# A change to a kernel

A Trainium2 kernel in raw Bass. Each change is traced through the code before it is run; then its result is given, and at the end why.

## The inputs

From the reference program:

~~~python
D_MODEL = 1024
BATCH = 1
SEQ = 512
DEPTH = 1
CHUNK = 64
NORM_EPS = 1e-6
N_HEADS_A = 4
HEAD_DIM_A = 128
KEY_DIM_A = N_HEADS_A * HEAD_DIM_A
VAL_DIM_A = N_HEADS_A * HEAD_DIM_A
CONV_WIDTH = 4
CONV_DIM = 2 * KEY_DIM_A + VAL_DIM_A
N_Q_HEADS_B = 8
N_KV_HEADS_B = 2
GQA_GROUP = N_Q_HEADS_B // N_KV_HEADS_B
HEAD_DIM_B = 64
Q_DIM_B = N_Q_HEADS_B * HEAD_DIM_B
KV_DIM_B = N_KV_HEADS_B * HEAD_DIM_B
WINDOW = 128
WINDOW_CHUNKS = WINDOW // CHUNK
IN_PROJ_WIDTHS = (CONV_DIM, VAL_DIM_A, N_HEADS_A, N_HEADS_A, Q_DIM_B, KV_DIM_B, KV_DIM_B, D_MODEL, D_MODEL)
IN_PROJ_DIM = sum(IN_PROJ_WIDTHS)
N_EXPERT_GROUPS = 4
EXPERTS_PER_GROUP = 4
N_EXPERTS = N_EXPERT_GROUPS * EXPERTS_PER_GROUP
TOP_K_IN_GROUP = 2
D_FF_EXPERT = 256
kernel_name = "hybrid_deltanet_swa_hmoe_block"
_drawn_inputs = setup_inputs
def setup_inputs(seed: int = 0) -> dict:
    key = jax.random.key(seed)
    ks = jax.random.split(key, 20)
    f32 = jnp.float32
    L = DEPTH
    def dense(k, shape, fan_in):
        return jax.random.normal(k, shape, f32) * fan_in ** -0.5
    def gain(k, shape):
        return 1.0 + 0.02 * jax.random.normal(k, shape, f32)
    dt = jnp.exp(jax.random.uniform(ks[5], (L, N_HEADS_A), f32, jnp.log(1e-3), jnp.log(1e-1)))
    return {
        "x": jax.random.normal(ks[0], (BATCH, SEQ, D_MODEL), f32),
        "norm_mix_w": gain(ks[1], (L, D_MODEL)),
        "w_in": dense(ks[2], (L, D_MODEL, IN_PROJ_DIM), D_MODEL),
        "conv_w": dense(ks[3], (L, CONV_WIDTH, CONV_DIM), CONV_WIDTH),
        "a_log": jnp.log(jax.random.uniform(ks[4], (L, N_HEADS_A), f32, 1.0, 16.0)),
        "dt_bias": dt + jnp.log(-jnp.expm1(-dt)),
        "delta_norm_w": gain(ks[6], (L, HEAD_DIM_A)),
        "sinks": 0.5 * jax.random.normal(ks[7], (L, N_Q_HEADS_B), f32),
        "w_out_a": dense(ks[8], (L, VAL_DIM_A, D_MODEL), VAL_DIM_A),
        "w_out_b": dense(ks[9], (L, Q_DIM_B, D_MODEL), Q_DIM_B),
        "w_out": dense(ks[10], (L, D_MODEL, D_MODEL), D_MODEL),
        "norm_ffn_w": gain(ks[11], (L, D_MODEL)),
        "w_router_group": dense(ks[12], (L, D_MODEL, N_EXPERT_GROUPS), D_MODEL),
        "b_router_group": 0.01 * jax.random.normal(ks[13], (L, N_EXPERT_GROUPS), f32),
        "w_router_expert": dense(ks[14], (L, D_MODEL, N_EXPERTS), D_MODEL),
        "b_router_expert": 0.01 * jax.random.normal(ks[15], (L, N_EXPERTS), f32),
        "w_gate": dense(ks[16], (L, N_EXPERTS, D_MODEL, D_FF_EXPERT), D_MODEL),
        "w_up": dense(ks[17], (L, N_EXPERTS, D_MODEL, D_FF_EXPERT), D_MODEL),
        "w_down": dense(ks[18], (L, N_EXPERTS, D_FF_EXPERT, D_MODEL), D_FF_EXPERT),
        "norm_final_w": gain(ks[19], (D_MODEL,)),
    }
def setup_inputs(seed=0):
    import zlib
    import numpy as np
    out = dict(_drawn_inputs(seed))
    spreads = {}
    factors = {'norm_mix_w': 2.678,
     'delta_norm_w': 12.297,
     'sinks': 64.0,
     'b_router_group': 54.081,
     'b_router_expert': 38.696,
     'norm_final_w': 8.067,
     'norm_ffn_w': 8.0}
    for name, (base, spread) in spreads.items():
        noise = np.random.default_rng([zlib.crc32(name.encode()), seed]).standard_normal(out[name].shape)
        drawn = base * np.exp(spread * noise) if base else spread * noise
        out[name] = __import__('jax').numpy.asarray(drawn.astype(out[name].dtype))
    for name, factor in factors.items():
        out[name] = (out[name] * factor).astype(out[name].dtype)
    return out
~~~

## The kernel

This version passes the check below. Parts that the changes do not touch are left out, as marked.

~~~python
from contextlib import ExitStack
import numpy as np
import concourse.bass as bass
from concourse import mybir
F32 = mybir.dt.float32
F32R = mybir.dt.float32r
ALU = mybir.AluOpType
ACT = mybir.ActivationFunctionType
AX = mybir.AxisListType
P = 128
D = 1024
S = 512
KT = D // P
TT = S // P
# ... lines 15 to 24 left out
NE = NG * EG
# ... lines 26 to 33 left out
C_GB = C_GA + D
U = 2048
RING = 2
# ... lines 37 to 41 left out
Z_ITEMS = KEYS_A // P
SIDE_ITEMS = 2 * (U_BRANCH - U_SIDE)
CONV_ITEMS = CONV // P
# ... lines 45 to 49 left out
KIND_G, KIND_U, KIND_D = 0, 1, 2
OVER = 2 * S // P - 1
UNITS = NE + OVER
SEQ = [0, 1, 2, 3]
# ... lines 54 to 57 left out
UH = U // 2
# ... lines 59 to 61 left out
def build(nc, a, out):
    ctx = ExitStack()
    cursor = [16512]
    def at(name, shape, dt, offset):
        return nc.alloc_sbuf_tensor_at(name, shape, dt, offset=offset)
# ... lines 67 to 72 left out
    with ctx:
        def sem(name):
            return ctx.enter_context(nc.semaphore(name))
        raw = [new(f"w_raw{i}", [P, U]) for i in range(RING)]
        whi = [new(f"w_hi{i}", [P, U], F32R) for i in range(RING)]
        wlo = [new(f"w_lo{i}", [P, U], F32R) for i in range(RING)]
        r_g = region(4 * 3 * 4 * S)
        r_h = region(4 * 2 * KT * S)
        h_hi = at("h_hi", [P, KT, S], F32R, r_h)
        h_lo = at("h_lo", [P, KT, S], F32R, r_h + 4 * KT * S)
        m_hi = at("merged_hi", [P, KT, S], F32R, r_h)
        m_lo = at("merged_lo", [P, KT, S], F32R, r_h + 4 * KT * S)
# ... lines 85 to 93 left out
        r_x = region(4 * TT * D)
        x = at("x_T", [P, TT, D], F32, r_x)
        gt = [at(f"gates_F{j}", [P, 4, S], F32, o) for j, o in enumerate((r_x, r_x + 8192, r_g + 16384, r_g))]
        r_o = region(4 * TT * D + 64)
        ob_hi = at("oB_hi", [P, 4, S], F32R, r_o)
        ob_lo = at("oB_lo", [P, 4, S], F32R, r_o + 4 * 4 * S)
        y = at("y_T", [P, TT, D], F32, r_x)
# ... lines 101 to 103 left out
        front = [at(f"row_sums{i}", [P, HA, P], F32, o) for i, o in enumerate((r_o + 8256, r_o + 10304, r_tmp, r_tmp + 2048))]
        dec_l = [at(f"decay_to_earlier{i}", [P, HA, P], F32, r_o + 12352 + 2048 * i) for i in range(2)]
        sq_kq = at("square_kq_T", [P, HA, P], F32, r_tmp + 12288)
        junk = at("square_junk", [P, D], F32, r_tmp)
        junk_f = at("square_junk_final", [P, D], F32, r_main)
# ... lines 109 to 123 left out
        pb = [at(f"probs{i}", [P, GRP, 2 * P], F32, o) for i, o in enumerate((r_x + 6144, r_tmp))]
# ... lines 125 to 139 left out
        ffn_raw = 16512
        eraw = [at(f"ew_raw{i}", [P, UH], F32, (r_g if i < 6 else r_b) + 4096 * (i % 6)) for i in range(EXPERT_RING)]
        gu_at = (r_main, ffn_raw)
        gu_hi = [at(f"gate_up_hi{i}", [P, 2, KT, FF], F32R, gu_at[i]) for i in range(2)]
        gu_lo = [at(f"gate_up_lo{i}", [P, 2, KT, FF], F32R, gu_at[i] + 16384) for i in range(2)]
        dn_hi = at("down_hi", [P, 2, D], F32R, ffn_raw + 32768)
# ... lines 146 to 152 stand in the diff
        xg = [at(f"unit_tokens{i}", [P, D], F32, r_h + 4096 * i) for i in range(2)]
        ot = [at(f"unit_out{i}", [P, D], F32, r_h + 8192 + 4096 * i) for i in range(2)]
        xs_hi = [at(f"unit_in_hi{i}", [P, KT, P], F32R, r_h + 16384 + 8192 * i) for i in range(2)]
        xs_lo = [at(f"unit_in_lo{i}", [P, KT, P], F32R, r_h + 20480 + 8192 * i) for i in range(2)]
        eg = at("gate_silu", [P, FF], F32, r_b + 8192)
        ea = [at(f"hidden_T{i}", [P, FF], F32, r_b + 9216 + 1024 * i) for i in range(2)]
        ea_hi = at("hidden_hi", [P, 2, P], F32R, r_tmp + 12288)
        ea_lo = at("hidden_lo", [P, 2, P], F32R, r_tmp + 13312)
        nfin = at("norm_final_b", [P, D], F32, r_tmp + 4096)
        nffn = at("norm_ffn_b", [P, D], F32, r_tmp + 8192)
        pair = [at(f"expert_rows{k}", [P, TT, D], F32, r_main + 16384 * k) for k in range(2)]
        out_t = at("out_T", [P, TT, D], F32, ffn_raw)
# ... lines 165 to 194 left out
        assert rt_at[0] <= r_o + 4 * TT * D + 64, rt_at[0] - r_o
# ... lines 196 to 202 left out
        invT = [at(f"inv_T{i}", [P, HA, P], F32, o) for i, o in enumerate((r_tmp + 12288, room))]
        mxs, nmx, esk, sms, den = ([at(f"{n_}{i}", [P, GRP], F32, room + 2048 + 64 * q + 32 * i) for i in range(2)]
                                   for q, n_ in enumerate(("score_max", "score_max_neg", "sink_term", "prob_sum", "prob_norm")))
        cols = new("small_cols", [P, 65])
        ssq = new("sum_squares", [P, TT])
        rst = new("rms_factor", [P, TT])
# ... lines 209 to 227 left out
        before = new("earlier_tokens", [P, P])
# ... lines 229 to 241 left out
        ridx = new("row_index", [P, UNITS + 1, 2], I32)
# ... lines 243 to 245 left out
        ps = [ctx.enter_context(nc.psum_tensor(f"bank{i}", [P, S], F32)) for i in range(8)]
        x_in = [sem(f"x_in{t}") for t in range(TT)]
        small_in = sem("small_in")
        raw_in = [sem(f"raw_in{i}") for i in range(RING)]
# ... lines 250 to 252 left out
        hi_done, lo_done = sem("w_hi_done"), sem("w_lo_done")
# ... lines 254 to 285 left out
        rows_out = sem("ffn_rows_out")
# ... lines 287 to 289 left out
        ot_out = [sem(f"unit_rows_out{i}") for i in range(2)]
# ... lines 291 to 293 left out
        xt_ps, xs_hi_done, xs_lo_done = sem("unit_in_ps"), sem("unit_in_hi_done"), sem("unit_in_lo_done")
        gu_ps, gsilu, hid_done, hidt_ps = sem("gate_up_ps"), sem("gate_silu_done"), sem("hidden_done"), sem("hidden_F_ps")
        hid_hi, hid_lo, dn_ps, ot_done = sem("hidden_hi_done"), sem("hidden_lo_done"), sem("down_ps"), sem("unit_out_done")
        pair_in = [sem(f"expert_rows_in{t}") for t in range(TT)]
        tok_added = sem("y_added")
        pool_set = sem("gpsimd_set")
        IDENT_SET, CONSTS, DIST_SET, ROUTE_CONSTS, ZERO_SET, SUB_DONE = range(1, 7)
        choice_step = sem("choice_step")
        GD_IN, ED_IN, SEL_DONE, EXPERTS_KNOWN = range(1, 5)
# ... lines 303 to 308 stand in the diff
            if u < 6:
                c0 = P * CONV_ORDER[2 * u]
                return [(r, w_in[:, :, c0:c0 + 256])]
            if u < 8:
                q = w_in[:, :, C_QB:C_QB + HB * DB].rearrange("p k (g j c) -> p k j g c", g=KVB, j=GRP)
                return [(r[:, :, 128 * i + 64 * g:128 * i + 64 * g + 64], q[:, :, 2 * (u - 6) + i, g, :])
                        for i in range(2) for g in range(KVB)]
            if u < U_BRANCH:
# ... lines 317 to 319 left out
                elif v < 2:
# ... lines 321 to 329 left out
            return [(raw[u % RING][:, :].rearrange("p (k n) -> p k n", k=4),
# ... lines 331 to 333 left out
        def raw_value(u):
            return 16 * sum(unit_dmas(v) for v in range(u % RING, u + 1, RING))
# ... lines 336 to 348 left out
        def code_units(b):
            if b < EARLY:
                return ((0, 1), (1, 3), (4, 4), (8, 4), (12, 4))[b]
            return NE + 2 * (b - EARLY), min(2, UNITS - NE - 2 * (b - EARLY))
# ... lines 353 to 359 left out
        def out_count(n_, kh, t=TT - 1):
            return (TT + 1) * n_ + (t + 2 if kh else 1)
        def wait_used(eng, v):
            if v < U_SIDE:
                eng.wait_ge(proj_ps, 2 * (v + 1))
            elif v < U_BRANCH:
                eng.wait_ge(side_ps, 2 * (v - U_SIDE + 1))
            elif v < U_OUT:
# ... lines 368 to 371 left out
        for c in range(3 * UNITS):
            if c < 4:
                owner = c // 2
            elif c >= 3 * UNITS - 2:
                owner = c - 2 * UNITS
            else:
                owner = ((c + 2) // 3, (c - 5) // 3, c // 3)[(c + 2) % 3]
            for half in range(2):
                n = 2 * c + half
                LOADS.append((owner, n % EXPERT_RING))
        LOADS = [sum(1 for o, r in LOADS[:i + 1] if r == LOADS[i][1] and (SEQ[o] < NE) == (SEQ[LOADS[i][0]] < NE))
                 for i in range(len(LOADS))]
        def down_home(u):
# ... lines 385 to 390 stand in the diff
            if kind == KIND_G:
                c = 3 * u - 2 if u > 1 else 2 * u
            elif kind == KIND_U:
                c = 3 * u if u > 1 else 2 * u + 1
            else:
                c = 3 * u + 5 if u < UNITS - 2 else 3 * UNITS - (UNITS - u)
# ... lines 397 to 400 left out
        h_rows = nc.dram_tensor("ffn_rows", (S, D), F32)
        o_rows = nc.dram_tensor("expert_rows_hbm", (2 * S, D), F32)
# ... lines 403 to 407 left out
        kv_ = lambda r: r[:, :].rearrange("p (k n) -> p k n", k=KT)
# ... lines 409 to 420 left out
        @block.sync
        def _(sp):
            for t in range(TT):
                sp.dma_start(x[:, t, :], a["x"][0, t * P:(t + 1) * P, :]).then_inc(x_in[t], 16)
            for u in range(UNITS_PRE):
                if u >= RING:
# ... lines 427 to 432 stand in the diff
                    for b in range(P // BLOCK):
                        bs = slice(BLOCK * b, BLOCK * (b + 1))
                        sp.dma_start(low_hbm[TT * HA * b:TT * HA * (b + 1), :].rearrange("c (i j) -> i c j", i=BLOCK),
                                     low[bs, :, :, bs].rearrange("p t h j -> p (t h) j")).then_inc(scratch_out, 16)
                    sp.wait_ge(scratch_out, 16 * (TT + P // BLOCK))
                    for half in range(2):
                        sp.dma_start(sub_l[64 * half:64 * half + 64, :, :].rearrange("p i j -> p (i j)"),
                                     low_hbm[:, :]).then_inc(low_in, 16)
                if u == U_SIDE + 3:
                    sp.wait_ge(pool_set, SUB_DONE)
                    for half in range(2):
                        for b in range(P // BLOCK):
                            c0 = BLOCK * b + HALF * half
                            p0 = 64 * half + TT * HA * b
                            sp.dma_start(inv_hbm[BLOCK * b:BLOCK * (b + 1), :, c0:c0 + HALF].rearrange("i c n -> c i n"),
                                         sub_x[p0:p0 + TT * HA, :, :]).then_inc(scratch_out, 16)
                    sp.wait_ge(scratch_out, 16 * (TT + 3 * (P // BLOCK)))
                    sp.wait_ge(front_done, TT)
                    sp.dma_start(inv[:, :, :, :].rearrange("p t h c -> p (t h) c"), inv_hbm[:, :, :]).then_inc(inv_in, 16)
                if u == U_SIDE + 4:
                    sp.dma_start(rw_raw[:, :, 0:NG], a["w_router_group"][0].rearrange("(k p) n -> p k n", k=KT)).then_inc(x2_in, 16)
                    sp.dma_start(rw_raw[:, :, NG:], a["w_router_expert"][0].rearrange("(k p) n -> p k n", k=KT)).then_inc(x2_in, 16)
                if u == 1:
                    sp.dma_start(ba_raw[:, :, :], w_in[:, :, C_BA:C_BA + 8]).then_inc(small_in, 16)
                    sp.dma_start(dtb[:, :], a["dt_bias"].to_broadcast([P, HA])).then_inc(small_in, 16)
                    sp.dma_start(alog[:, :], a["a_log"].to_broadcast([P, HA])).then_inc(small_in, 16)
                    sp.dma_start(sinkb[:, :], a["sinks"].to_broadcast([P, HB])).then_inc(small_in, 16)
                    sp.dma_start(brg[:, 0:NG], a["b_router_group"].to_broadcast([P, NG])).then_inc(small_in, 16)
                    sp.dma_start(brg[:, NG:], a["b_router_expert"].to_broadcast([P, NE])).then_inc(small_in, 16)
                    sp.wait_ge(pool_set, ZERO_SET)
                    for t in range(TT):
                        sp.dma_start(inv_hbm[:, HA * t:HA * (t + 1), :],
                                     sub_t[:, :, :].rearrange("p i c -> p (i c)").rearrange("p (h c) -> p h c", h=HA)).then_inc(scratch_out, 16)
            sp.wait_ge(mul_done, 16)
            sp.dma_start(y[:, :, :], a["x"][0].rearrange("(t p) d -> p t d", p=P)).then_inc(x2_in, 16)
            sp.dma_start(nfin[:, :], a["norm_final_w"].rearrange("(o d) -> o d", o=1).to_broadcast([P, D])).then_inc(x2_in, 16)
            sp.dma_start(nffn[:, :], a["norm_ffn_w"].to_broadcast([P, D])).then_inc(x2_in, 16)
            def load(kind, u):
                if SEQ[u] >= NE:
                    return
                for half in range(2):
                    slot, _, count = place(kind, u, half)
                    if count > EXPERT_RING:
                        sp.wait_ge(elo_done, count - EXPERT_RING)
                    src = (w_gate_v, w_up_v, w_down_v)[kind][SEQ[u]]
                    src = src[:, half, :] if kind == KIND_D else src[:, UH * half:UH * (half + 1)]
                    sp.dma_start(eraw[slot][:, :], src).then_inc(eraw_in[slot], 16)
            for u in range(2):
                load(KIND_G, u)
                load(KIND_U, u)
            for t in range(TT):
                if t < TT - 1:
# ... lines 485 to 491 stand in the diff
                load(KIND_U, u + 1)
            load(KIND_D, UNITS - 2)
            load(KIND_D, UNITS - 1)
            sp.wait_ge(ot_out[(UNITS - 2) % 2], 16 * ((UNITS - 2) // 2 + 1))
            sp.wait_ge(ot_out[(UNITS - 1) % 2], 16 * ((UNITS - 1) // 2 + 1))
            sp.wait_ge(gu_ps, UNITS)
            for t in range(TT):
                for k in range(2):
                    sp.dma_start(pair[k][:, t, :], o_rows[S * k + t * P:S * k + (t + 1) * P, :]).then_inc(pair_in[t], 16)
            for t in range(TT):
                sp.wait_ge(fin_done, t + 1)
                sp.dma_start(out[0, t * P:(t + 1) * P, :], out_t[:, t, :]).then_inc(stored, 16)
            sp.wait_ge(stored, 16 * TT)
        @block.gpsimd
        def _(pool):
# ... lines 507 to 553 left out
            for j in range(BLOCK - 1):
# ... lines 555 to 557 left out
                ins = nc.gpsimd.tensor_tensor(sub_x[:, j + 1:, :], sub_x[:, j + 1:, :], sub_t[:, j + 1:, :], ALU.subtract)
# ... lines 559 to 562 left out
            def fetch(u):
# ... lines 564 to 567 left out
                nc.gpsimd.indirect_dma_start(
                    out=xg[u % 2][:, :], out_offset=None, in_=h_rows[:, :],
                    in_offset=bass.IndirectOffsetOnAxis(ap=ridx[:, c, 1:2], axis=0),
                    bounds_check=S - 1, oob_is_err=False).then_inc(xg_in[u % 2], 16)
            def load_extra(kind, u):
                if u >= UNITS or SEQ[u] < NE:
                    return
                x_ = SEQ[u] - NE
                pool.wait_ge(choice_step, EXPERTS_KNOWN)
                for half in range(2):
                    slot, _, count = place(kind, u, half)
                    pool.wait_ge(elo_done, count - EXPERT_RING)
                    c = 2 * (kind == KIND_D) + half
                    nc.gpsimd.indirect_dma_start(
                        out=eraw[slot][:, :], out_offset=None, in_=weight_rows[kind],
# ... lines 583 to 589 stand in the diff
                    bounds_check=2 * S - 1, oob_is_err=False).then_inc(ot_out[u % 2], 16)
            pool.wait_ge(rows_out, 16 * TT)
            for u in range(4):
                fetch(u)
            for u in range(UNITS):
                if u + 4 < UNITS:
                    fetch(u + 4)
# ... lines 597 to 601 left out
        def _(act):
# ... lines 603 to 607 left out
            def split_hi(u):
                act.wait_ge(raw_in[u % RING], raw_value(u))
                if u >= RING:
                    wait_used(act, u - RING)
                act.activation(whi[u % RING][:, :], raw[u % RING][:, :], ACT.Copy).then_inc(hi_done, 1)
            act.dma_start(rows[0:8, :], a["norm_mix_w"][0].rearrange("(k p) -> k p", p=P)).then_inc(rows_in, 16)
            act.dma_start(rows[8:56, :], a["conv_w"][0].rearrange("j (i p) -> (j i) p", p=P)).then_inc(rows_in, 16)
            act.dma_start(rows[56:57, :], a["delta_norm_w"]).then_inc(rows_in, 16)
            act.dma_start(rows[57:65, :], a["norm_ffn_w"][0].rearrange("(k p) -> k p", p=P)).then_inc(rows_in, 16)
            act.wait_ge(fills_set, 1)
            link(act.activation(warm[:, :], epsb[:, :], ACT.Sqrt))
            for t in range(TT):
# ... lines 620 to 629 stand in the diff
            act.wait_ge(small_in, 96)
            act.activation(ba_hi[:, :, :], ba_raw[:, :, :], ACT.Copy).then_inc(ba_hi_done, 1)
            split_hi(1)
            def conv_silu(i):
                act.wait_ge(conv_done, i + 1)
                act.activation(fm[:, CONV_ORDER[i], :], cacc[i % 2][:, :], ACT.Silu).then_inc(silu_done, 1)
            def square_sums(q):
# ... lines 637 to 644 left out
            def decay_exps(t):
                act.wait_ge(dec_in, t + 1)
                act.activation(dec_l[t % 2][:, :, :], dec_l[t % 2][:, :, :], ACT.Exp, scale=-1.0).then_inc(dec_done, 1)
                act.activation(kq[:, t, :, :], kq[:, t, :, :], ACT.Exp).then_inc(dec_done, 1)
                act.activation(front[t][:, :, :], bank4(2 + t % 2), ACT.Exp).then_inc(dec_done, 1)
            for i in range(ITEMS):
                act.wait_ge(proj_ps, i + 1)
                if i < CONV_ITEMS:
# ... lines 653 to 655 left out
                    act.activation(xpad[i % 2][:, 3:3 + S], ps[i % 2][:, :], ACT.Copy).then_inc(proj_evac, 1)
                elif i < 16:
                    act.activation(qb[:, i - 12, :], ps[i % 2][:, :], ACT.Copy).then_inc(proj_evac, 1)
                elif i == 16:
                    act.activation(kb[:, :], ps[i % 2][:, :], ACT.Copy).then_inc(proj_evac, 1)
                else:
                    act.activation(v_f[:, :], ps[i % 2][:, :], ACT.Copy).then_inc(proj_evac, 1)
# ... lines 663 to 666 left out
                if i == 4:
# ... lines 668 to 671 left out
                    link(act.activation(ga3[:, :, :], ga2[:, :, :], ACT.Exp, scale=-1.0))
# ... lines 673 to 683 left out
            act.activation(vb[:, :, :], bank4(4), ACT.Copy).then_inc(vb_done, 1)
            def side_copy(f):
                act.wait_ge(side_ps, f + 1)
                if f < Z_ITEMS:
                    dst = fm[:, CONV_ITEMS + f, :]
                else:
                    dst = gt[(f - Z_ITEMS) // 4][:, (f - Z_ITEMS) % 4, :]
                act.activation(dst, side_bank(f)[:, :], ACT.Copy).then_inc(side_evac, 1)
# ... lines 692 to 700 left out
            for a_ in range(2 * TT):
                m, g = a_ // 2, a_ % 2
                if m:
# ... lines 704 to 706 left out
                    act.activation(pt[:, 0, :, :], bank4(2), ACT.Copy).then_inc(pt_prev, 1)
# ... lines 708 to 710 left out
                act.activation(pt[:, 1, :, :], bank4(3), ACT.Copy).then_inc(pt_cur, 1)
# ... lines 712 to 717 left out
                if g == 1:
                    act.wait_ge(obt_ps, m + 1)
                    act.activation(ob_hi[:, :, m * P:(m + 1) * P], bank4(5), ACT.Copy).then_inc(ob_hi_done, 1)
# ... lines 721 to 730 left out
            def inv_turned(n_):
                act.wait_ge(turn_ps, n_ + 1)
                act.activation(invT[n_ % 2][:, :, :], bank4(2), ACT.Copy).then_inc(turned, 1)
            def low_inv(c):
                act.wait_ge(lx_ps, c + 1)
                act.activation(d_x[:, :, :], bank4(2), ACT.Copy).then_inc(lx_done, 1)
            def gated_hi(m):
                act.wait_ge(oaf_done, m + 1)
                act.activation(oa_hi[:, :, m * P:(m + 1) * P], d_of[:, :, :], ACT.Copy).then_inc(oa_hi_done, 1)
# ... lines 740 to 744 left out
            for m in range(TT):
# ... lines 746 to 750 left out
                act.activation(d_vn[:, :, :], bank4(6), ACT.Copy).then_inc(vn_done, 1)
# ... lines 752 to 771 left out
            for j in range(4):
                act.activation(gt[j][:, :, :], gt[j][:, :, :], ACT.Sigmoid).then_inc(sg_done, 1)
                for r in range(2):
                    act.wait_ge(mul_done, 4 * j + 3 + r)
                    act.activation(m_hi[:, 2 * j + r, :], mrg[:, r, :], ACT.Copy).then_inc(mg_hi, 1)
# ... lines 777 to 779 left out
            def split_expert(kind, u):
                if kind == KIND_D:
                    if u == UNITS - 1:
                        act.wait_ge(gu_ps, u)
                    elif u:
                        act.wait_ge(dn_ps, u)
                    dst = [down_home(u)[0][:, h, :] for h in range(2)]
                else:
                    if u >= 2:
                        act.wait_ge(gu_ps, u - 1)
                    dst = halves(gu_hi[u % 2], kind)
                for half in range(2):
                    slot, arrived, _ = place(kind, u, half)
                    act.wait_ge(raw_sem(u, slot), arrived)
                    act.activation(dst[half], eraw[slot][:, :], ACT.Copy).then_inc(ehi_done, 1)
            for t in range(TT):
# ... lines 796 to 800 left out
                act.activation(hf[0][:, :, t * P:(t + 1) * P], bank4(4 + t % 3), ACT.Copy).then_inc(hf_act, 1)
            def last_features(half):
                for k in range(4):
                    ins = act.activation(last_f[:, 4 * half + k, :], hf[half][:, k, S - P:], ACT.Copy,
                                         scale=cols[:, 57 + 4 * half + k:58 + 4 * half + k])
                return ins
            act.wait_ge(lo_done, split_count(UNITS_PRE - 1))
            act.wait_ge(hf_act, TT)
            last_features(0)
            for t in range(TT):
                act.wait_ge(y_done, 4 + t + 1)
                if t:
                    act.wait_ge(ssq2, t)
                act.activation(junk_m[:, :], y[:, t, :], ACT.Square, accum_out=ssq[:, t:t + 1]).then_inc(ssq2, 1)
                act.wait_ge(ssq2, t + 1)
                act.activation(rst[:, t:t + 1], ssq[:, t:t + 1], ACT.Sqrt, scale=1.0 / D, bias=epsb[:, :]).then_inc(rms_root, 1)
            act.wait_ge(hf_dve, TT)
            last_features(1).then_inc(hf_act, 1)
# ... lines 819 to 825 stand in the diff
            act.wait_ge(choice_step, ED_IN)
            act.activation(dif[:, :], dif[:, :], ACT.Exp).then_inc(choice_exp, 1)
            split_expert(KIND_G, 1)
            split_expert(KIND_U, 1)
            def split_in_hi(u):
                act.wait_ge(xt_ps, u + 1)
                if u >= 2:
                    act.wait_ge(gu_ps, u - 1)
                for h in range(2):
                    act.activation(xs_hi[u % 2][:, 4 * h:4 * h + 4, :], bank4(turn_bank_of(u, h)), ACT.Copy).then_inc(xs_hi_done, 1)
            def unit_out(u):
# ... lines 837 to 844 stand in the diff
                if u:
                    act.wait_ge(gu_ps, u)
                    if u >= 2:
                        act.wait_ge(hid_done, u - 1)
# ... lines 849 to 855 stand in the diff
                if u:
                    if u < UNITS:
                        split_expert(KIND_D, u - 1)
                    act.wait_ge(hidt_ps, u)
                    act.activation(ea_hi[:, :, :], hid_bank(u - 1), ACT.Copy).then_inc(hid_hi, 1)
                if u == UNITS - 1:
# ... lines 862 to 867 stand in the diff
                act.wait_ge(tok_added, t + 1)
                if t:
                    act.wait_ge(ssq2, TT + t)
                act.activation(junk[:, :], y[:, t, :], ACT.Square, accum_out=ssq[:, t:t + 1]).then_inc(ssq2, 1)
                act.wait_ge(ssq2, TT + t + 1)
                act.activation(rst[:, t:t + 1], ssq[:, t:t + 1], ACT.Sqrt, scale=1.0 / D, bias=epsb[:, :]).then_inc(rms_root, 1)
        @block.vector
        def _(dve):
# ... lines 876 to 880 left out
            def split_lo(u):
                s = u % RING
                dve.wait_ge(hi_done, split_count(u))
                dve.tensor_tensor(wlo[s][:, :], raw[s][:, :], whi[s][:, :].bitcast(F32), ALU.subtract).then_inc(lo_done, 1)
            dve.memset(epsb[:, :], EPS).then_inc(fills_set, 1)
            for i in range(EG):
                dve.memset(prio[:, i:i + 1], float(EG - i))
            for t in range(TT):
                if t == 2:
                    dve.wait_ge(rows_ps, 1)
                    dve.tensor_copy(cols[:, :], ps[7][:, 0:65]).then_inc(cols_done, 1)
# ... lines 892 to 902 stand in the diff
            dve.wait_ge(hi_done, split_count(0))
            dve.tensor_tensor(kv_(wlo[0])[:, :, P:], kv_(raw[0])[:, :, P:], kv_(whi[0])[:, :, P:].bitcast(F32),
                              ALU.subtract).then_inc(lo_done, 1)
            for i in range(2):
                dve.memset(xpad[i][:, 0:3], 0.0).then_inc(fills_set, 1)
            dve.wait_ge(ba_hi_done, 1)
            dve.tensor_tensor(ba_lo[:, :, :], ba_raw[:, :, :], ba_hi[:, :, :].bitcast(F32), ALU.subtract).then_inc(ba_lo_done, 1)
# ... lines 910 to 937 left out
            def decay_args(t):
                dve.wait_ge(row_ps, t + 1)
                for h in range(HA):
                    dve.scalar_tensor_tensor(dec_l[t % 2][:, h, :], bank4(2 + t % 2)[:, h, :], gT[:, t, h:h + 1], late[:, :],
                                             ALU.subtract, ALU.add)
                for h in range(HA):
                    ins = dve.scalar_tensor_tensor(kq[:, t, h, :], bank4(2 + t % 2)[:, h, :], gT[:, t, h:h + 1], negm[:, :],
                                                   ALU.subtract, ALU.add)
# ... lines 946 to 959 left out
            for i in range(ITEMS):
# ... lines 961 to 967 left out
                if i == 6:
# ... lines 969 to 971 left out
                    dve.tensor_tensor(gsum[:, 1, :], gsum[:, 2, :], gsum[:, 0, :], ALU.subtract).then_inc(gsum_sub, 1)
# ... lines 973 to 1024 left out
            def score_max(a_):
# ... lines 1026 to 1039 left out
                dve.tensor_tensor(esk[v][:, :], sinkb[:, heads], mxs[v][:, :], ALU.subtract).then_inc(max_done, 1)
            def out_lo(m):
                dve.wait_ge(ob_hi_done, m + 1)
                ts = slice(m * P, (m + 1) * P)
                dve.tensor_tensor(ob_lo[:, :, ts], bank4(5), ob_hi[:, :, ts].bitcast(F32), ALU.subtract).then_inc(ob_lo_done, 1)
# ... lines 1045 to 1084 left out
            def gated_lo(m):
                dve.wait_ge(oa_hi_done, m + 1)
                ts = slice(m * P, (m + 1) * P)
                dve.tensor_tensor(oa_lo[:, :, ts], d_of[:, :, :], oa_hi[:, :, ts].bitcast(F32), ALU.subtract).then_inc(oa_lo_done, 1)
# ... lines 1089 to 1134 left out
            for j in range(4):
# ... lines 1136 to 1148 left out
                for r in range(2):
                    dve.wait_ge(mg_hi, 2 * j + r + 1)
                    dve.tensor_tensor(m_lo[:, 2 * j + r, :], mrg[:, r, :], m_hi[:, 2 * j + r, :].bitcast(F32),
                                      ALU.subtract).then_inc(mg_lo, 1)
                split_lo(U_BRANCH + 2 + j)
            split_lo(UNITS_PRE - 2)
            def split_expert_lo(kind, u):
                for half in range(2):
                    slot, _, count = place(kind, u, half)
                    dve.wait_ge(ehi_done, count)
                    if kind == KIND_D:
                        dst, hi = down_home(u)[1][:, half, :], down_home(u)[0][:, half, :]
                    else:
                        dst, hi = halves(gu_lo[u % 2], kind)[half], halves(gu_hi[u % 2], kind)[half]
                    dve.tensor_tensor(dst, eraw[slot][:, :], hi.bitcast(F32), ALU.subtract).then_inc(elo_done, 1)
# ... lines 1164 to 1177 left out
            def residual(n_, t):
                dve.wait_ge(out_used, out_count(n_, 1, t))
                o = y[:, t, 512 * n_:512 * (n_ + 1)]
                dve.tensor_tensor(o, o, ps[4 * (1 - n_) + t][:, :], ALU.add).then_inc(y_done, 1)
            def ffn_root(t):
                dve.wait_ge(rms_root, t + 1)
# ... lines 1184 to 1190 stand in the diff
                dve.tensor_copy(hf[1][:, :, t * P:(t + 1) * P], bank4(4 + (TT + t) % 3)).then_inc(hf_dve, 1)
            for t in range(TT):
                residual(0, t)
            split_lo(UNITS_PRE - 1)
            split_expert_lo(KIND_G, 0)
            split_expert_lo(KIND_U, 0)
            residual(1, 0)
            for t in range(1, TT):
                residual(1, t)
                residual_features(t - 1)
# ... lines 1201 to 1209 stand in the diff
                link(dve.tensor_tensor(key, key, bc_mid(prio[:, :], TT), ALU.mult))
                link(dve.tensor_reduce(kmx[:, :], key, AX.X, ALU.max))
                link(dve.tensor_tensor(oh, key, bc_last(kmx[:, :], EG), ALU.is_equal))
            def over_experts(ap):
                return ap.unsqueeze(3).broadcast_to([P, TT, NG, EG])
            def over_groups(ap):
                return ap.unsqueeze(2).broadcast_to([P, TT, NG, EG])
            dve.wait_ge(lg_ps, TT)
            for t in range(TT):
                ins = dve.scalar_tensor_tensor(lg[:, t, :], ps[7][:, (NG + NE) * t:(NG + NE) * (t + 1)], rst[:, t:t + 1],
# ... lines 1220 to 1223 left out
            dve.tensor_tensor(gex[:, :, :], gl, bc_last(gmx[:, :], NG), ALU.subtract).then_inc(choice_step, 1)
# ... lines 1225 to 1232 left out
            dve.tensor_tensor(dif[:, :], m2[:, :], m1[:, :], ALU.subtract).then_inc(choice_step, 1)
# ... lines 1234 to 1258 left out
            def row_ids(b):
                u0, n_u = code_units(b)
                dve.wait_ge(ids_ps, b + 1)
                codes = code_bank(b)[:, 3 * u0:3 * (u0 + n_u)].rearrange("p (u c) -> p u c", c=3)
                link(dve.tensor_scalar(idf[:, 0:n_u, :], codes[:, :, 0:2], -float(P), EMPTY, ALU.mult, ALU.add))
                dve.tensor_tensor(ridx[:, u0:u0 + n_u, :], idf[:, 0:n_u, :], codes[:, :, 2:3].broadcast_to([P, n_u, 2]),
# ... lines 1265 to 1272 stand in the diff
            row_ids(2)
            one_hots(4)
            row_ids(3)
            dve.wait_ge(choice_exp, GD_OUT)
            link(dve.tensor_reduce(gsm[:, :], gex[:, :, :], AX.X, ALU.add))
            link(dve.reciprocal(gp[:, :], gsm[:, :]))
# ... lines 1279 to 1283 left out
            row_ids(4)
            split_expert_lo(KIND_G, 1)
            def split_in_lo(u):
                for h in range(2):
                    dve.wait_ge(xs_hi_done, 2 * u + h + 1)
                    ins = dve.tensor_tensor(xs_lo[u % 2][:, 4 * h:4 * h + 4, :], bank4(turn_bank_of(u, h)),
                                            xs_hi[u % 2][:, 4 * h:4 * h + 4, :].bitcast(F32), ALU.subtract)
                ins.then_inc(xs_lo_done, 1)
            def extra_units():
# ... lines 1293 to 1301 left out
                link(dve.tensor_tensor(obase[:, :], ends[:, :], ovn[:, :], ALU.subtract))
# ... lines 1303 to 1309 left out
                link(dve.tensor_tensor(zf[:, :, :], bc_mid(dpos[:, :], OVER), bc_last(slot_c[:, :], 2 * TT), ALU.subtract))
# ... lines 1311 to 1315 left out
            for u in range(UNITS + 1):
# ... lines 1317 to 1321 left out
                if 0 < u < UNITS - 1:
                    split_expert_lo(KIND_G, u + 1)
                if u + 1 < UNITS:
# ... lines 1325 to 1327 left out
                if u:
                    if u < UNITS:
                        split_expert_lo(KIND_D, u - 1)
                    dve.wait_ge(hid_hi, u)
                    dve.tensor_tensor(ea_lo[:, :, :], hid_bank(u - 1), ea_hi[:, :, :].bitcast(F32),
                                      ALU.subtract).then_inc(hid_lo, 1)
                if u == UNITS - 1:
                    split_expert_lo(KIND_D, u)
                if 0 < u < UNITS - 1:
                    split_expert_lo(KIND_U, u + 1)
                if 1 <= u <= 4:
                    row_ids(EARLY + u - 1)
                    if u < 4:
                        one_hots(EARLY + u)
            def add_experts(t):
                dve.wait_ge(pair_in[t], 32)
# ... lines 1344 to 1349 stand in the diff
                dve.scalar_tensor_tensor(out_t[:, t, :], y[:, t, :], rst[:, t:t + 1], nfin[:, :],
                                         ALU.mult, ALU.mult).then_inc(fin_done, 1)
            add_experts(0)
            for t in range(1, TT):
                add_experts(t)
                final_norm(t - 1)
            final_norm(TT - 1)
        @block.tensor
        def _(pe):
            def three(out_ap, lhs_hi, lhs_lo, rhs_hi, rhs_lo, first, last):
                pe.matmul(out_ap, lhs_hi, rhs_hi, start=first, stop=False)
                pe.matmul(out_ap, lhs_hi, rhs_lo, start=False, stop=False)
                return pe.matmul(out_ap, lhs_lo, rhs_hi, start=False, stop=last)
# ... lines 1363 to 1405 left out
                                    start=True, stop=True)
                ins.then_inc(kq_ps if q else kk_ps, 1)
            for i in range(ITEMS):
                u, half = i // 2, i % 2
                hi = whi[u % RING][:, :].rearrange("p (k n) -> p k n", k=KT)
                lo = wlo[u % RING][:, :].rearrange("p (k n) -> p k n", k=KT)
# ... lines 1412 to 1424 stand in the diff
                        g_all = gdt[:, :, :].rearrange("p t h -> p (t h)")
                        pe.matmul(ps[5][:, 0:16], tri[:, :], g_all, start=True, stop=True)
                        pe.matmul(ps[5][:, 16:32], ones[:, :], g_all, start=True, stop=True).then_inc(gsum_ps, 1)
                    wh, wl = (w[:, k, 128 * half:128 * half + 128] for w in (hi, lo))
                    ins = three(bank[:, :], wh, wl, h_hi[:, k, :], h_lo[:, k, :], k == 0, k == KT - 1)
                ins.then_inc(proj_ps, 1)
# ... lines 1431 to 1460 left out
            def side(steps):
                for _ in range(steps):
# ... lines 1463 to 1465 left out
                    hi, lo = kv_(whi[u % RING]), kv_(wlo[u % RING])
                    cs = slice(P * (f % 2), P * (f % 2 + 1))
                    if k == 0:
                        pe.wait_ge(lo_done, split_count(u))
                        if f >= 2:
                            pe.wait_ge(side_evac, f - 1)
                    ins = three(side_bank(f)[:, :], hi[:, k, cs], lo[:, k, cs], h_hi[:, k, :], h_lo[:, k, :],
# ... lines 1473 to 1565 left out
            for m in range(TT):
# ... lines 1567 to 1586 left out
                src = d_r if m else d_v[0]
                for h in range(HA):
                    ins = pe.matmul(bank4(6)[:, h, :], invT[m % 2][:, h, :], src[:, h, :], start=True, stop=True)
# ... lines 1590 to 1624 left out
            for j in range(4):
                u = U_BRANCH + j
                hi, lo = kv_(whi[u % RING]), kv_(wlo[u % RING])
                pe.wait_ge(lo_done, split_count(u))
                for r in range(4):
# ... lines 1630 to 1637 left out
                    for k in range(4):
                        kk = k + (4 if r < 2 else 0)
                        ins = three(branch_bank(j, r)[:, :], hi[:, kk, cs], lo[:, kk, cs], xh[:, k, :], xl[:, k, :],
                                    k == 0, k == 3)
                    ins.then_inc(mg_ps, 1)
            def residual_turn(half, t):
# ... lines 1644 to 1647 left out
                elif q >= 3:
# ... lines 1649 to 1665 left out
            for n_ in range(2):
                for kh in range(2):
                    u = U_OUT + 2 * n_ + kh
                    hi, lo = (w[u % RING][:, :].rearrange("p (k n) -> p k n", k=4) for w in (whi, wlo))
                    pe.wait_ge(lo_done, split_count(u))
# ... lines 1671 to 1673 left out
                    for t in range(TT):
                        ts = slice(t * P, (t + 1) * P)
                        for k in range(4):
                            kk = 4 * kh + k
                            ins = three(ps[4 * (1 - n_) + t][:, :], m_hi[:, kk, ts], m_lo[:, kk, ts], hi[:, k, :], lo[:, k, :],
# ... lines 1679 to 1727 left out
            def unit_in(u):
# ... lines 1729 to 1731 left out
                elif u:
                    pe.wait_ge(xs_lo_done, u)
# ... lines 1734 to 1737 left out
            def gate_up(u, ks):
                b = u % 2
                for k in ks:
                    ins = three(ps[b][:, :], xs_hi[b][:, k, :], xs_lo[b][:, k, :], gu_hi[b][:, :, k, :], gu_lo[b][:, :, k, :],
                                k == 0, k == KT - 1)
                if ks[-1] == KT - 1:
                    ins.then_inc(gu_ps, 1)
            def hidden_f(u):
                pe.wait_ge(hid_done, u + 1)
                for f in range(2):
                    ins = pe.transpose(hid_bank(u)[:, f, :], ea[u % 2][:, P * f:P * (f + 1)], ident[:, :])
                ins.then_inc(hidt_ps, 1)
# ... lines 1750 to 1762 stand in the diff
            for u in range(UNITS):
                if u + 1 < UNITS:
                    unit_in(u + 1)
                if 1 <= u <= 4:
                    row_codes(EARLY + u - 1)
                pe.wait_ge(elo_done, place(KIND_U, u)[2])
                pe.wait_ge(xs_lo_done, u + 1)
# ... lines 1770 to 1777 left out
            hidden_f(UNITS - 1)
            down(UNITS - 1)
# ... lines 1780 to 1782 left out
def kernel(**inputs):
# ... lines 1784 to 1791 left out
    out = nc.dram_tensor("out_y", (1, S, D), F32, kind="ExternalOutput").ap()
# ... lines 1793 to 1795 left out
~~~

## The check

Each version is built for the chip and then run in the instruction-level simulator with its race detector on. The run must end, and the outputs must be finite and agree with the reference within bounds. A version can fail by a data race, a semaphore race, a deadlock, NaN or inf, wrong values, a read of memory that it has not written, or a refusal by the build. The simulator fills memory that was never written with NaN and refuses most reads of bytes that still belong to an earlier tile. The race detector takes semaphore waits and drains, with what follows from them, as order. Queue order serves between TensorE's matmuls and transposes, except in the row-tile case below; on another engine it does not order a compute instruction's write after an earlier compute instruction's read, whatever the distance. It also counts as data races, when nothing orders them, two engines on one PSUM bank and 32-partition quadrant, reads included; two matmuls from different row tiles of one tiling mode into one bank and quadrant; and two Pool instructions in which different Q7 cores both read or both write the same 16 partitions, the cores being counted from each operand's start partition. A wait on an engine's compute instruction covers its earlier compute instructions. Most reads of SBUF or PSUM bytes last written under another tensor's name are refused, padding included.

## Change 1, to the kernel above

~~~diff
--- before.py
+++ after.py
@@ -146,7 +146,7 @@
         dn_lo = at("down_lo", [P, 2, D], F32R, ffn_raw + 40960)
         dn_hi_end = at("down_hi_last", [P, 2, D], F32R, gu_at[UNITS % 2])
         dn_lo_end = at("down_lo_last", [P, 2, D], F32R, gu_at[UNITS % 2] + 16384)
-        tx = at("ffn_in_T", [P, TT, D], F32, r_h)
+        tx = [at(f"ffn_in_T{t}", [P, D], F32, r_h + o) for t, o in enumerate((0, 4096, 16384, 12288))]
         hf = [at(f"residual_F{i}", [P, 4, S], F32, o) for i, o in enumerate((r_o, r_b + 8192))]
         junk_m = at("square_junk_ffn", [P, D], F32, ffn_raw + 8192)
         last_f = at("last_rows_F", [P, KT, P], F32, ffn_raw + 12288)
@@ -303,6 +303,7 @@
         choice_exp = sem("choice_exp")
         ROW_SCALED, GD_OUT, ED_OUT = range(1, 4)
         fin_done, stored = sem("final_done"), sem("stored")
+        first_in, first_hi, first_lo = sem("w_first_rows_in"), sem("w_first_rows_hi"), sem("w_first_rows_lo")
         w_in = a["w_in"][0].rearrange("(k p) n -> p k n", p=P)
         def unit_sources(u):
             r = raw[u % RING][:, :].rearrange("p (k n) -> p k n", k=KT)
@@ -385,6 +386,8 @@
             return (dn_hi_end, dn_lo_end) if u == UNITS - 1 else (dn_hi, dn_lo)
         def turn_bank_of(u, h):
             return (5, 4)[h] if u == 1 else 2 + h
+        def down_banks(u):
+            return (2, 3) if u == UNITS - 1 else (5, 6)
         def raw_sem(u, slot):
             return eraw_in[slot] if SEQ[u] < NE else extra_in[slot // 2]
         def place(kind, u, half=1):
@@ -427,6 +430,9 @@
                     sp.wait_ge(hi_done, split_count(u - RING))
                     sp.wait_ge(lo_done, split_count(u - RING))
                 for dst, src in unit_sources(u):
+                    if u == 0:
+                        sp.dma_start(dst[:, 0:KT // 2, :], src[:, 0:KT // 2, :]).then_inc(first_in, 16)
+                        dst, src = dst[:, KT // 2:, :], src[:, KT // 2:, :]
                     sp.dma_start(dst, src).then_inc(raw_in[u % RING], 16)
                 if u == U_SIDE - 1:
                     sp.wait_ge(low_done, TT)
@@ -485,7 +491,7 @@
                     sp.wait_ge(t_scaled, t + 1)
                 else:
                     sp.wait_ge(choice_exp, ROW_SCALED)
-                sp.dma_start(h_rows[t * P:(t + 1) * P, :], tx[:, t, :]).then_inc(rows_out, 16)
+                sp.dma_start(h_rows[t * P:(t + 1) * P, :], tx[t][:, :]).then_inc(rows_out, 16)
             for u in range(1, UNITS - 1):
                 load(KIND_G, u + 1)
                 load(KIND_D, u - 1)
@@ -583,7 +589,7 @@
                         in_offset=bass.IndirectOffsetOnAxis(ap=wix[:, x_, c:c + 1], axis=0),
                         bounds_check=2 * P * NE - 1, oob_is_err=False).then_inc(extra_in[slot // 2], 16)
             def spread(u):
-                pool.wait_ge(ot_done, u + 1)
+                pool.wait_ge(ot_done, u + 2 if u == UNITS - 1 else u + 1)
                 nc.gpsimd.indirect_dma_start(
                     out=o_rows[:, :], out_offset=bass.IndirectOffsetOnAxis(ap=ridx[:, SEQ[u], 0:1], axis=0),
                     in_=ot[u % 2][:, :], in_offset=None,
@@ -620,10 +626,13 @@
                 act.wait_ge(x_in[t], 16)
                 link(act.activation(junk[:, :], x[:, t, :], ACT.Square, accum_out=ssq[:, t:t + 1]))
                 act.activation(rst[:, t:t + 1], ssq[:, t:t + 1], ACT.Sqrt, scale=1.0 / D, bias=epsb[:, :]).then_inc(ssq_done, 1)
-            act.wait_ge(raw_in[0], raw_value(0))
-            act.activation(kv_(whi[0])[:, :, 0:P], kv_(raw[0])[:, :, 0:P], ACT.Copy).then_inc(hi_done, 1)
+            act.wait_ge(first_in, 16)
+            act.activation(kv_(whi[0])[:, 0:KT // 2, 0:P], kv_(raw[0])[:, 0:KT // 2, 0:P], ACT.Copy).then_inc(first_hi, 1)
             act.wait_ge(cols_done, 1)
             for k in range(KT):
+                if k == KT // 2:
+                    act.wait_ge(raw_in[0], raw_value(0))
+                    act.activation(kv_(whi[0])[:, KT // 2:, 0:P], kv_(raw[0])[:, KT // 2:, 0:P], ACT.Copy).then_inc(hi_done, 1)
                 act.wait_ge(ht_ps, k + 1)
                 act.activation(h_hi[:, k, :], ps[k][:, :], ACT.Copy, scale=cols[:, k:k + 1]).then_inc(ht_hi, 1)
             act.activation(kv_(whi[0])[:, :, P:], kv_(raw[0])[:, :, P:], ACT.Copy).then_inc(hi_done, 1)
@@ -819,7 +828,7 @@
             act.wait_ge(ffn_rooted, TT)
             act.wait_ge(tt_ps, 2 * TT + 1)
             for h in range(2):
-                ins = act.activation(tx[:, TT - 1, S * h:S * (h + 1)], ps[2 + h][:, :], ACT.Copy, scale=rst[:, TT - 1:TT])
+                ins = act.activation(tx[TT - 1][:, S * h:S * (h + 1)], ps[2 + h][:, :], ACT.Copy, scale=rst[:, TT - 1:TT])
             ins.then_inc(choice_exp, 1)
             act.wait_ge(choice_step, GD_IN)
             act.activation(gex[:, :, :], gex[:, :, :], ACT.Exp).then_inc(choice_exp, 1)
@@ -837,8 +846,8 @@
                 act.wait_ge(dn_ps, u + 1)
                 if u >= 2:
                     act.wait_ge(ot_out[u % 2], 16 * (u // 2))
-                for h in range(2):
-                    ins = act.activation(ot[u % 2][:, S * h:S * (h + 1)], ps[5 + h][:, :], ACT.Copy)
+                for h in range(1 if u == UNITS - 1 else 2):
+                    ins = act.activation(ot[u % 2][:, S * h:S * (h + 1)], ps[down_banks(u)[h]][:, :], ACT.Copy)
                 ins.then_inc(ot_done, 1)
             split_in_hi(0)
             for u in range(UNITS + 1):
@@ -849,7 +858,7 @@
                     act.activation(eg[:, :], ps[(u - 1) % 2][:, 0:FF], ACT.Silu).then_inc(gsilu, 1)
                 if 0 < u < UNITS - 1:
                     split_expert(KIND_G, u + 1)
-                if u >= 2:
+                if 2 <= u < UNITS:
                     unit_out(u - 2)
                 if u + 1 < UNITS:
                     split_in_hi(u + 1)
@@ -862,6 +871,7 @@
                     split_expert(KIND_D, u)
                 if 0 < u < UNITS - 1:
                     split_expert(KIND_U, u + 1)
+            unit_out(UNITS - 2)
             unit_out(UNITS - 1)
             act.activation(warm[:, :], epsb[:, :], ACT.Sqrt)
             for t in range(TT):
@@ -892,11 +902,15 @@
                 dve.wait_ge(ssq_done, t + 1)
                 link(dve.reciprocal(rst[:, t:t + 1], rst[:, t:t + 1]))
                 dve.tensor_scalar(x[:, t, :], x[:, t, :], rst[:, t:t + 1], None, ALU.mult).then_inc(x_scaled, 1)
-            dve.wait_ge(hi_done, 1)
-            dve.tensor_tensor(kv_(wlo[0])[:, :, 0:P], kv_(raw[0])[:, :, 0:P], kv_(whi[0])[:, :, 0:P].bitcast(F32),
-                              ALU.subtract).then_inc(lo_done, 1)
+            dve.wait_ge(first_hi, 1)
+            dve.tensor_tensor(kv_(wlo[0])[:, 0:KT // 2, 0:P], kv_(raw[0])[:, 0:KT // 2, 0:P],
+                              kv_(whi[0])[:, 0:KT // 2, 0:P].bitcast(F32), ALU.subtract).then_inc(first_lo, 1)
             dve.wait_ge(cols_done, 1)
             for k in range(KT):
+                if k == KT // 2:
+                    dve.wait_ge(hi_done, 1)
+                    dve.tensor_tensor(kv_(wlo[0])[:, KT // 2:, 0:P], kv_(raw[0])[:, KT // 2:, 0:P],
+                                      kv_(whi[0])[:, KT // 2:, 0:P].bitcast(F32), ALU.subtract).then_inc(lo_done, 1)
                 dve.wait_ge(ht_hi, k + 1)
                 dve.scalar_tensor_tensor(h_lo[:, k, :], ps[k][:, :], cols[:, k:k + 1],
                                          h_hi[:, k, :].bitcast(F32), ALU.mult, ALU.subtract).then_inc(ht_lo, 1)
@@ -1184,7 +1198,7 @@
                 dve.reciprocal(rst[:, t:t + 1], rst[:, t:t + 1]).then_inc(ffn_rooted, 1)
                 dve.wait_ge(ffn_rooted, t + 1)
             def ffn_norm(t):
-                dve.scalar_tensor_tensor(tx[:, t, :], y[:, t, :], rst[:, t:t + 1], nffn[:, :],
+                dve.scalar_tensor_tensor(tx[t][:, :], y[:, t, :], rst[:, t:t + 1], nffn[:, :],
                                          ALU.mult, ALU.mult).then_inc(t_scaled, 1)
             def residual_features(t):
                 dve.wait_ge(tt_ps, TT + t + 1)
@@ -1201,9 +1215,10 @@
                 if t < TT - 1:
                     ffn_root(t - 1)
                     ffn_norm(t - 1)
+                if t == TT - 2:
+                    ffn_root(t)
+                    ffn_norm(t)
             residual_features(TT - 1)
-            ffn_root(TT - 2)
-            ffn_norm(TT - 2)
             ffn_root(TT - 1)
             def one_hot(oh, v, vmax, key):
                 link(dve.tensor_tensor(key, v, bc_last(vmax, EG), ALU.is_equal))
@@ -1265,8 +1280,8 @@
                                   ALU.add).then_inc(ids_done, 1)
                 dve.wait_ge(ids_done, b + 1)
             one_hots(0)
+            row_ids(0)
             one_hots(1)
-            row_ids(0)
             one_hots(2)
             row_ids(1)
             one_hots(3)
@@ -1344,6 +1359,11 @@
                 link(dve.scalar_tensor_tensor(y[:, t, :], pair[0][:, t, :], w1[:, t:t + 1], y[:, t, :], ALU.mult, ALU.add))
                 dve.scalar_tensor_tensor(y[:, t, :], pair[1][:, t, :], w2[:, t:t + 1], y[:, t, :],
                                          ALU.mult, ALU.add).then_inc(tok_added, 1)
+            def unit_out_half(u):
+                dve.wait_ge(dn_ps, u + 1)
+                dve.wait_ge(ot_out[u % 2], 16 * (u // 2))
+                dve.tensor_copy(ot[u % 2][:, S:], ps[down_banks(u)[1]][:, :]).then_inc(ot_done, 1)
+            unit_out_half(UNITS - 1)
             def final_norm(t):
                 dve.wait_ge(rms_root, TT + t + 1)
                 link(dve.reciprocal(rst[:, t:t + 1], rst[:, t:t + 1]))
@@ -1412,13 +1432,15 @@
                 if i:
                     pe.wait_ge(lo_done, split_count(u))
                 else:
-                    pe.wait_ge(lo_done, 1)
+                    pe.wait_ge(first_lo, 1)
                     pe.wait_ge(pool_set, CONSTS)
                 if i >= 2:
                     pe.wait_ge(proj_evac, i - 1)
                 bank = ps[i % 2]
                 for k in range(KT):
                     if i == 0:
+                        if k == KT // 2:
+                            pe.wait_ge(lo_done, 1)
                         pe.wait_ge(ht_lo, k + 1)
                     if i == 6 and k == 2:
                         pe.wait_ge(gates_done, 2)
@@ -1750,13 +1772,15 @@
             def down(u):
                 pe.wait_ge(elo_done, place(KIND_D, u)[2])
                 pe.wait_ge(hid_lo, u + 1)
-                if u:
+                if u == UNITS - 1:
+                    pe.wait_ge(xs_lo_done, UNITS)
+                elif u:
                     pe.wait_ge(ot_done, u)
                 w_hi, w_lo = down_home(u)
                 for n_ in range(2):
                     ns = slice(S * n_, S * (n_ + 1))
                     for f in range(2):
-                        ins = three(ps[5 + n_][:, :], ea_hi[:, f, :], ea_lo[:, f, :], w_hi[:, f, ns], w_lo[:, f, ns],
+                        ins = three(ps[down_banks(u)[n_]][:, :], ea_hi[:, f, :], ea_lo[:, f, :], w_hi[:, f, ns], w_lo[:, f, ns],
                                     f == 0, f == 1)
                 ins.then_inc(dn_ps, 1)
             unit_in(0)
~~~

### Trace

**Step 1. The hunks in order.**
- `tx` becomes four tiles at `r_h` + 0, 4096, 16384, 12288.
- New semaphores `first_in`, `first_hi`, `first_lo`.
- `down_banks(u)`: (2,3) for unit 22, else (5,6).
- SP splits the unit 0 weight load: rows k 0..3 on `first_in`, 4..7 on `raw_in[0]`.
- SP stores `tx[t]`.
- `spread(22)` waits `ot_done` 24 in place of 23.
- ACT splits the first high part, the second half coming at k = 4.
- ACT writes `tx[3]`.
- `unit_out(22)` on ACT copies one half only.
- `unit_out(21)` leaves iteration 23 and goes after the loop.
- DVE splits the first low part likewise.
- `ffn_norm` writes `tx[t]`; `ffn_root(2)` and `ffn_norm(2)` move into trip t = 2.
- `row_ids(0)` moves ahead of `one_hots(1)`.
- DVE gains `unit_out_half(22)`, which increments `ot_done`.
- PE item 0 waits `first_lo`, then `lo_done` 1 at k = 4.
- `down(22)` waits `xs_lo_done` 23 in place of `ot_done` 22, and writes banks 2 and 3.

**Step 2. Does `tx[2]` at 16384 overwrite live `m_lo`?** `m_lo` starts at `r_h + 16384` with 2048 bytes per k, so `tx[2]` covers k 0 and 1. These are read with kh = 0. `residual(1, 2)` waits `out_used` for `out_count(1,1,2)` = 5 + 4 = 9, past the kh = 0 count of 6. The Trainium skill's TensorE page says matmuls complete in program order, so these reads are over. `tx[0]` and `tx[1]` keep their places. `tx[3]` covers `m_hi` k 6 and 7, exactly as before.

**Step 3. Later users of 16384..20480.** `xs_hi[0]` sits there. ACT writes it after `xt_ps` 1. Pool issues the fetches after `pool.wait_ge(rows_out, 16 * TT)`, so all four stores have read `tx` by then. The wait inside `unit_in` on the fetched rows is left out, but the transposes consume what those fetches deliver. The store of `tx[2]` waits `t_scaled` 3, which `ffn_norm(2)` raises as the third increment.

**Step 4. Can `ffn_root(2)` in trip 2 block?** It needs `rms_root` 3. ACT needs `y_done` 4 + 3 = 7 for that. DVE has given four increments in the `residual(0, t)` loop and three from `residual(1, 0..2)`, which makes 7. ACT's `hf_dve` wait comes after its loop. `ffn_rooted` stays in order 1, 2, 3, 4. It does not block.

**Step 5. First weight unit.** `unit_sources(0)` gives one pair, so `first_in` and `raw_in[0]` each get 16 from their own DMA. ACT converts k 0..3, raises `first_hi`, and at k = 4 waits `raw_in[0]` and raises `hi_done` to 1. The remainder, `[:, :, P:]`, follows both waits and makes 2. DVE waits `first_hi`, and at k = 4 waits `hi_done` 1; ACT reaches that increment after `ht_hi` 4, needing nothing from DVE's k = 4. PE takes k 0..3 after `first_lo` and the rest after `lo_done` 1. SP's refill of `raw[0]` at u = 2 waits both split counts, and these cover the earlier reads on the same engines. No cycle and no open read here.

**Step 6. Banks 2 and 3 for `down(22)`.** Their printed unit-phase users are the transposes from `turn_bank_of`. `xs_lo_done` 23 means DVE has finished reading unit 22's turns, and `split_in_lo` waited on each `xs_hi_done`, so ACT has finished too. `hid_bank` and `code_bank` are left out. The first product of each bank has `start` true.

**Step 7. The wait that left with `unit_out(21)`.** In iteration 23 it supplied `dn_ps` 22 before the write `ea_hi` for unit 22, while `down(21)` reads `ea_hi`. Is that write now open? ACT still waits `hidt_ps` 23, raised by `hidden_f(22)`, which stands after the PE loop. `down(21)` belongs to the loop, whose exact lines are left out; only `hidden_f(UNITS - 1)` and `down(UNITS - 1)` are printed after it. PE completion in order then covers it. The `ea_lo` write waits `hid_hi` 23 and inherits this.

**Step 8. Who raises `ot_done`, by count.** ACT gives one each for units 0..20 inside the loop: 21. After the loop it gives the 22nd for unit 21 and one more for the first half of unit 22. DVE gives one for the second half. The total is 24, which `spread(22)` awaits. `spread(21)` still waits `u + 1` = 22.

**Step 9. Can DVE's increment count toward 22?** DVE's waits before its copy are `dn_ps` 23 and `ot_out[0]` 16 * 11 = 176. The second means spreads 0, 2, .., 20 are complete, and `spread(20)` needed only `ot_done` 21. The first needs `down(22)`, which waits `elo_done`, `hid_lo` 23 and `xs_lo_done` 23.
`hid_lo` 23 rests on `hid_hi` 23, which ACT raises in iteration 23, before `unit_out(21)`. The old wait of `down(22)` on `ot_done` 22 would have ordered this, and the diff removes it.
So, with `ot_done` at 21, two increments are free to come first: ACT's copy of unit 21 and DVE's half of unit 22. If DVE's lands first, the value is 22 and `spread(21)` starts although `ot[1]` may not be written.

**Step 10. Does another line order them?** DVE's last trip, u = 23, depends on ACT through `gsilu` and `hid_hi`, both raised before ACT leaves its loop. `unit_out_half` stands before `add_experts(0)`, so `pair_in` does not precede it. The left-out lines 1317 to 1321 belong to a trip that must finish before `hid_lo` 23. A wait there on `ot_done` 22 would be circular, since ACT's `unit_out(21)` waits only `dn_ps` 22 but stands after `hid_hi` 23, which itself needs DVE's hidden rows. Nothing supplies the order. In likely timing ACT's copies end before twelve further matmuls, so values may come out right, but the order is not established.

**Step 11. Remaining places.** DVE copies bank 3 while ACT copies bank 2: different banks, disjoint halves of `ot[0]`, and both wait `ot_out[0]` 176. An fp32 PSUM to SBUF copy is legal on VectorE. SP's final waits, `ot_out[1]` 176 and `ot_out[0]` 192, match 11 and 12 spreads. `row_ids(0)` needs `ids_ps` 1, and batch 0 is unit 0 alone, so `one_hots(0)` should suffice; the PE side is left out.

**Step 12. Weighing.** The weight split, the `tx` layout and the banks hold on the printed lines. The fault is `ot_done`: the wait for 22 in `spread(21)` can be met by ACT's or by DVE's increment, with no order between them. This holds on every run for a detector that works from order. The unordered read of `ot[1]` is its consequence. The forecast is a semaphore race.

Verdict before the run: it fails with a semaphore race (chance of passing: 6 in 100).

### Result

The version failed with a semaphore race.

~~~text
SemaphoreRace: DVE (I-3970) increments semaphore 237:unit_out_done from 23 to 24 and is not ordered after Pool (I-1248)'s wait for it >= 22, which can be met by Activation (I-2430) (incremented it to 22) and also by this update: on hardware the wait may pass after either.
~~~

## Trying a fix

Step 9 found this: DVE I-3970 is the increment in `unit_out_half(22)`, Pool I-1248 the wait for 22 in `spread(21)`, Activation I-2430 `unit_out(21)`. A repair must order DVE's increment after Activation's 22nd; a wait in `unit_out_half` does so without delaying `down(22)`.

~~~diff
--- before.py
+++ after.py
@@ -1361,4 +1361,5 @@
                                          ALU.mult, ALU.add).then_inc(tok_added, 1)
             def unit_out_half(u):
+                dve.wait_ge(ot_done, u)
                 dve.wait_ge(dn_ps, u + 1)
                 dve.wait_ge(ot_out[u % 2], 16 * (u // 2))
~~~

With `ot_done` 22 awaited on DVE, only ACT's first 22 increments can meet that wait or `spread(21)`'s. ACT's 23rd follows its own 22nd, and DVE's increment follows the wait, so both are ordered; `spread(22)` still counts 24. `unit_out(21)` needs `dn_ps` 22 and `spread(19)`, nothing DVE does later, so no cycle arises. The remaining risk is a second fault at the tail or on left-out lines, such as those of `hid_bank`. The balance favours a pass. Chance of passing: 90 in 100.

The patched version passed the check.

The pass confirms that the added wait closes the race on `ot_done`, and it cures the fault: `spread(21)` can no longer start on DVE's increment. The patch gives up one freedom, since DVE's half of unit 22 can no longer run before ACT's copy of unit 21. The halves of unit 22 may still overlap. The order is not the only repair, as "must" in the try suggests: a semaphore of its own for DVE's half, awaited by `spread(22)` beside `ot_done` 23, would also keep that increment out of the count for `spread(21)`. The pass proves no single hunk alone, and the patched version was not run on a chip.

## Why change 1 failed

The rule behind the message: an increment that could meet a wait in place of one that it counted must be ordered after that wait, or after the increments that it counted. Before the change ACT alone incremented `ot_done`, so its own order supplied this.

A chip is exposed too: if DVE's increment came first, `spread(21)` could scatter `ot[1]` while it still holds unit 19's rows. No run on a chip shows whether this happens.

The trace in hindsight. The forecast was right. Steps 8 and 9 decided it, and both hold. Step 10 is wrong that `unit_out(21)` waits only `dn_ps` 22: it also waits `ot_out[1]` for 160, which does not change the outcome. A wait in lines 1317 to 1321 would be circular only ahead of DVE's hidden rows for unit 22, so the report, not that argument, shows that no left-out line orders the two increments. Steps 2, 3, 5, 6, 7, 10 and 11 lean partly on left-out lines: the increments of `out_used`, the wait in `unit_in`, `split_count`, the homes of `hid_bank` and `code_bank`, the PE loop, DVE's last trip and the PE side of `row_ids`. The pass of the patched version shows that the weight split, the `tx` places and banks 2 and 3 meet the check together.

To carry over. When a second engine starts to increment a counting semaphore, check every wait on it, not only the last: for each value, ask whether every increment that the wait does not count is ordered after the wait, or after the increments that it counts, above all where the same change moves or drops a wait that ordered the two.
